# Transformer block: NSA and MLA attention, convolutional gated feed-forward network, RMS norms

A Trainium2 kernel in Tile, and a series of changes to it. Each change is traced through the code, then its result is given.

The kernel keeps most activations feature-major in [128, 1024] tiles and splits the float32 operands of its projections into a high and a low float32r part, so that each of those products is three TensorE matmuls. SBUF tiles share a few tags with fixed slot counts (`s` 37, `h` 10, `w` 3, `wt` 4), and PSUM is split into tags `A`, `B` and `O`, which fill its eight banks. `attend` pipelines score rows, softmax, transposes and value products with a lag of four rows. The feed-forward projections form each 2×2 block product from seven block products, using the sums that `combine`, `Weights` and `prep_down` build. Callbacks queued by `later` are emitted between matmuls by `tick`, and Tile derives all waits from the tracked reads and writes.

## The inputs

The reference program's inputs, by name, type and shape:

~~~text
x: float32 [1, 1024, 1024]
attn_norm: float32 [1, 1024]
w_in: float32 [1, 1024, 1976]
q_norm: float32 [1, 384]
kv_norm: float32 [1, 256]
w_uq: float32 [1, 384, 768]
w_ukv: float32 [1, 256, 1024]
cmp_pos_k: float32 [1, 32, 64]
cmp_pos_v: float32 [1, 32, 64]
cmp_k_w1: float32 [1, 32, 64, 128]
cmp_k_w2: float32 [1, 128, 64]
cmp_v_w1: float32 [1, 32, 64, 128]
cmp_v_w2: float32 [1, 128, 64]
w_o: float32 [1, 1024, 1024]
ffn_norm: float32 [1, 1024]
w_up: float32 [1, 1024, 5632]
conv_w: float32 [1, 3, 5632]
conv_b: float32 [1, 5632]
w_down: float32 [1, 2816, 1024]
final_norm: float32 [1024]
~~~

## The kernel

This version passes the check below. Parts that the changes do not touch are left out, as marked.

~~~python
from contextlib import ExitStack
import numpy as np
import concourse.bass as bass
import concourse.tile as tile
from concourse import mybir
from concourse._compat import with_exitstack
F32 = mybir.dt.float32
F32R = mybir.dt.float32r
AF = mybir.ActivationFunctionType
OP = mybir.AluOpType
AX = mybir.AxisListType.X
PSUM = bass.MemoryType.PSUM
DRAM = bass.MemoryType.DRAM
P = 128
T = 1024
DM = 1024
NQ = T // P
KD = DM // P
RANK_Q, RANK_KV = 384, 256
NF = 2816 // P
EPS = 1e-6
BIG = 1e30
TOP = 3e38
NCMP = 63
MLA_SCALE = 96 ** -0.5
SLOPES = [2.0 ** -(h + 1) for h in range(8)]
C_AN, C_QN, C_KVN, C_FN, C_ON = 0, 8, 11, 13, 21
C_CW, C_CB = 29, 29 + 3 * 2 * NF
C_PK = C_CB + 2 * NF
C_PV = C_PK + 32
C_QS = C_PV + 32
C_SL = C_QS + 4
NPRM = C_SL + 8
NS = 37
NW = 3
NT = 4
NH = 10
WARM = 8
RC, RR = (6, 0), (6, 2)
@with_exitstack
def body(ctx: ExitStack, tc: tile.TileContext, io, out):
    nc = tc.nc
    sb = ctx.enter_context(tc.tile_pool(name="sb", bufs=1))
    ps = ctx.enter_context(tc.tile_pool(name="ps", bufs=1, space=PSUM))
    dr = ctx.enter_context(tc.tile_pool(name="dr", bufs=1, space=DRAM))
    uid = [0]
    def nm(s):
        uid[0] += 1
        return f"{s}{uid[0]}"
    def big(shape, dt=F32, name="s"):
        return sb.tile(shape, dt, name=nm(name), tag="s", bufs=NS)
    def half(shape, dt=F32, name="h"):
        return sb.tile(shape, dt, name=nm(name), tag="h", bufs=NH)
    def const(shape, dt=F32, name="c"):
        return sb.tile(shape, dt, name=name, bufs=1)
    def wide(shape, dt=F32, name="wt"):
        return sb.tile(shape, dt, name=nm(name), tag="wt", bufs=NT)
    def small(shape, tag, bufs, dt=F32):
        return sb.tile(shape, dt, name=nm(tag), tag=tag, bufs=bufs)
    def psA():
        return ps.tile([P, 2, 512], F32, name=nm("A"), tag="A", bufs=2)
    def psB():
        return ps.tile([P, 512], F32, name=nm("B"), tag="B", bufs=3)
# ... lines 64 to 70 left out
    def f(t):
        return t.bitcast(F32)
    def sub(e, o, a, b):
        if e == "dve":
            dve.tensor_tensor(out=o, in0=a, in1=f(b), op=OP.subtract)
        else:
            pool.tensor_tensor(out=o, in0=a, in1=f(b), op=OP.subtract)
    def split(x, he="act", le="pool", new=big):
        hi, lo = new(list(x.shape), F32R, "hi"), new(list(x.shape), F32R, "lo")
        if he == "act":
            act(hi, x, AF.Copy)
        else:
            dve.tensor_copy(hi, x)
        sub(le, lo, x, hi)
        return hi, lo
    def split_g(x, g):
        hi, lo = big(list(x.shape), F32R, "hi"), big(list(x.shape), F32R, "lo")
        act(hi, x, AF.Copy, scale=g)
        dve.scalar_tensor_tensor(lo, x, g, f(hi), op0=OP.mult, op1=OP.subtract)
        return hi, lo
# ... lines 91 to 95 left out
    dve.memset(ones, 1.0)
    def col(c, n=1):
        return prm[:, c:c + n]
    def load_w(ap, shape):
        w = sb.tile(shape, F32, name=nm("w"), tag="w", bufs=NW)
        with tc.issue_after(turn[load]):
            load(w, ap)
        return w
    def halves(t):
        return [t[:, 0:512], t[:, 512:1024]]
    clock, pend = [0], []
    def later(n, fn):
        pend.append((clock[0] + n, fn))
    def tick():
# ... lines 110 to 112 left out
        for _, fn in run_now:
            fn()
    def flush():
        while pend:
            tick()
    turn = {}
    def sumsq(acc, x, first, e=None):
        if first:
            act(acc, x, AF.Square)
            return
        s = big(list(x.shape), name="sq")
        act(s, x, AF.Square)
        (e or pool).tensor_tensor(out=acc, in0=s, in1=acc, op=OP.add)
    def rms_cols(accs, n):
        cs = []
        count = accs[0].shape[-1] // P
        for c in range(0, count, 4):
            w = min(4, count - c)
            b = psB()
            for k in range(w):
                for i, acc in enumerate(accs):
                    step = mm(b[:, k:k + 1], acc[:, (c + k) * P:(c + k + 1) * P], ones[:, 0:1],
                              start=i == 0, stop=i == len(accs) - 1)
                    turn["rms"] = step.ins
            v, t = [small([P, 4], n_, 2)[:, :w] for n_ in ("rmv", "rmt")]
            r = small([P, 4], "rmr", 10)[:, :w]
            dve.tensor_scalar(v, b[:, :w], 1.0 / n, EPS, op0=OP.mult, op1=OP.add)
            act(t, v, AF.Sqrt)
            dve.reciprocal(r, t)
            dve.tensor_tensor(out=t, in0=r, in1=r, op=OP.mult)
            dve.tensor_tensor(out=t, in0=t, in1=v, op=OP.mult)
            dve.tensor_scalar(t, t, -0.5, 1.5, op0=OP.mult, op1=OP.add)
            dve.tensor_tensor(out=r, in0=r, in1=t, op=OP.mult)
            cs += [r[:, k:k + 1] for k in range(w)]
        return cs
    def rms_rows(rs, cs):
        for c in range(0, len(cs), 4):
            w = min(4, len(cs) - c)
            b = psB()
            for k in range(w):
                step = mm(b[:, k * P:(k + 1) * P], cs[c + k].to_broadcast([P, P]), ident, start=True, stop=True)
                turn["rms"] = step.ins
            dve.tensor_copy(rs[:, c * P:(c + w) * P], b[:, :w * P])
    def mm3(outs, wh, wl, hs, ls, start, stop):
        n = len(outs)
        for c in range(n):
            mm(outs[c], wh, hs[c], start=start, stop=False)
            mm(outs[c], wh, ls[c], start=False, stop=False)
        for c in range(n):
            mm(outs[c], wl, hs[c], start=False, stop=stop)
    def evac_scaled(outs, scale, rs, name="z"):
        t = big([P, T], name=name)
        for c in range(2):
            dve.scalar_tensor_tensor(t[:, c * 512:(c + 1) * 512], outs[c], scale, rs[:, c * 512:(c + 1) * 512],
                                     op0=OP.mult, op1=OP.mult)
        return t
    def distance(shape, pattern, base, name, new):
        d = new(shape, name=name)
        pool.iota(d, pattern=pattern, base=base, channel_multiplier=1, allow_small_or_imprecise_dtypes=True)
        return d
    def mask_into(d, op, lim):
        m = big(list(d.shape), name="m")
        pool.tensor_scalar(m, d, lim, BIG, op0=op, op1=OP.mult)
        pool.tensor_tensor(out=d, in0=d, in1=m, op=OP.add)
    M_KC, M_VC, M_KS, M_KW, M_QN, M_CQ, M_CKV = 0, 1, 2, 3, 4, 8, 11
# ... lines 178 to 181 left out
    warm = psB()
    act(sq[:, 0:1], ones[:, 0:1], AF.Copy)
    for _ in range(WARM):
        mm(warm[:, :P], ones, ones, start=True, stop=True)
    def in_turn(dma, dst, src):
# ... lines 187 to 189 left out
        else:
            turn[dma] = dma(dst, src).ins
    def first_weights(m, k0, n, new, new_parts, e, dma):
        t, w = new([P, n, P], name="w0"), new_parts([P, 2, n, P], F32R, "w0p")
        in_turn(dma, t, io["w_in"][m][:, k0:k0 + n])
        def parts():
            act(w[:, 0], t, AF.Copy)
            sub(e, w[:, 1], t, w[:, 0])
# ... lines 198 to 209 left out
        def squares():
            sumsq(sq[:, s], x, k == 0, dve if k > 2 else pool)
# ... lines 212 to 260 left out
    ksw_d = dr.tile([2, P, T], F32, name="kswd")
    qn_d = dr.tile([P, 4, T], F32, name="qnd")
    move(ksw_d[0], ks_t)
    class Dense:
        def __init__(self, ap, done, mw=P):
            self.ap, self.done, self.mw = ap, done, mw
        def prep(self):
            self.w = split(load_w(self.ap, [P, KD, self.mw]), new=wide)
        def run(self):
# ... lines 270 to 287 left out
    def compress(src, pos0, w1n, w2n, put, t0):
        st = {}
        def gather():
# ... lines 291 to 294 left out
            for j in range(2):
                for g in range(2):
                    v = src[64 * g:64 * g + 64, :]
                    for par in range(2):
# ... lines 299 to 302 left out
                        e.tensor_tensor(out=bt[j][64 * par:64 * par + 64, :, g, :], in0=a,
                                        in1=pos[:, :, None].to_broadcast([64, 8, 63]), op=OP.add)
        def first():
            b = psB()
            for j in range(16):
                mm(b[:, :126], st["w1"][j // 8][:, j % 8], st["bt"][j // 8][:, j % 8].rearrange("p g n -> p (g n)"),
                   start=j == 0, stop=j == 15)
            st["hid"] = hid = half([P, 2, 63], name="hid")
            act(hid.rearrange("p g n -> p (g n)"), b[:, :126], AF.Gelu_apprx_tanh)
# ... lines 312 to 331 left out
    q_d = dr.tile([8, 2, 96, T], F32, name="qd")
    k_d = dr.tile([8, 2, 64, T], F32, name="kd")
    kr_d = dr.tile([2, 32, T], F32, name="krd")
    def rotate(t, n):
        w = big([P, T], name="sw")
        dve.stream_shuffle(out=w[:n], in_=t[:n], mask=[(j + 16) % 32 for j in range(32)])
        for c in range(2):
# ... lines 339 to 341 left out
            pool.tensor_tensor(out=t[:n, s], in0=t[:n, s], in1=w[:n, s], op=OP.add)
    def split_rows(t, n, le="dve", new=wide):
        h, l = new([P, T], F32R, "hi"), new([P, T], F32R, "lo")
        act(h[:n], t[:n], AF.Copy)
        (dve if le == "dve" else pool).tensor_tensor(out=l[:n], in0=t[:n], in1=f(h)[:n], op=OP.subtract)
        return h, l
    def done_kw(o):
        t = evac_scaled(o, 1.0, rs_x)
        move(ksw_d[1], t)
# ... lines 351 to 364 left out
        def rope_put():
            for j, t in enumerate(split_rows(kr, 32)):
                move(kr_d[j], f(t)[0:32])
        later(4, rope_k)
    lat = {n: dict(t=[], acc=big([P, T], name="acc"), rs=big([P, T], name="rs" + n)) for n in ("q", "kv")}
    def latent(n, m0, count, rank, gain):
        def done(o):
            L = lat[n]
# ... lines 373 to 377 left out
            def parts():
                L["parts"][i] = split_g(t, col(gain + i))
# ... lines 380 to 384 left out
    def q_tile(r):
        def done(o):
            move(qn_d[:, r], evac_scaled(o, col(C_QS + r), rs_x))
        return Dense(io["w_in"][M_QN + r], done)
    vsw = [big([P, 4, 256], name="vsw") for _ in range(2)]
    class Values:
        def prep(self):
            self.w = [split(load_w(io["w_v"][:, 4 * j:4 * j + 4], [P, 4, 256])) for j in range(2)]
        def run(self):
# ... lines 394 to 405 left out
    def weights(n, ap, kt, w):
        def go(k):
            wts.setdefault(n, []).append(split(load_w(ap[k * P:(k + 1) * P], [P, w])))
        return [lambda k=k: go(k) for k in range(kt)]
# ... lines 410 to 422 left out
    def mask_sel():
        dist["sel"] = d_sel = distance([P, T], [[-1, T]], T - P, "dsel", big)
        mask_into(d_sel, OP.is_lt, 0.0)
# ... lines 426 to 428 left out
    run_items(items)
    def proj(n, m, scale):
        w, L = wts[n], lat[n]
        a = psA()
        o = [a[:, 0], a[:, 1]]
        xs = L["parts"]
        for k in range(len(xs)):
            mm3(o, w[k][0][:, m * P:(m + 1) * P], w[k][1][:, m * P:(m + 1) * P], halves(xs[k][0]), halves(xs[k][1]),
                k == 0, k == len(xs) - 1)
            tick()
        return evac_scaled(o, scale, L["rs"], name="pr")
    vm = [big([P, 2, 512], name="v") for _ in range(4)]
    def mla_value(i):
        b = psB()
        s = slice(i * P, (i + 1) * P)
        ckv = lat["kv"]["parts"]
        for k in range(2):
            wh, wl = wts["kv"][k]
            mm(b, ckv[k][0][:, s], wh[:, 512:1024], start=k == 0, stop=False)
            mm(b, ckv[k][0][:, s], wl[:, 512:1024], start=False, stop=False)
            mm(b, ckv[k][1][:, s], wh[:, 512:1024], start=False, stop=k == 1)
        act(vm[i // 2][:, i % 2], b, AF.Copy, scale=lat["kv"]["rc"][i])
        tick()
    def put_rows(t, dst, m, le, new=wide):
        for j, t in enumerate(split_rows(t, P, le, new)):
            move(dst[2 * m:2 * m + 2, j, 0:64, :], f(t))
    def put_rope(t, m):
        for j, t in enumerate(split_rows(t, P)):
            move(q_d[4 * m:4 * m + 4, j, 64:96, :], f(t))
    for j, fn in enumerate(weights("kv", io["w_ukv"], 2, 1024)):
        later(4 + 3 * j, fn)
    for m in range(4):
        t = proj("q", m, -MLA_SCALE)
        later(1, lambda t=t, m=m: put_rows(t, q_d, m, "pool" if m % 2 else "dve"))
    for m in range(2):
        t = proj("q", 4 + m, -MLA_SCALE)
        later(2, lambda t=t: rotate(t, P))
        later(9, lambda t=t, m=m: put_rope(t, m))
    kd = {}
    def dup(j, g):
        t = sb.tile([P, T], F32, name=nm("kw"), tag="w", bufs=NW)
        for q in range(2):
            load(t[64 * q:64 * q + 64], ksw_d[j][64 * g:64 * g + 64])
        kd[j, g] = split(t)
    for j in range(2):
        for g in range(2):
            later(1 + 3 * g + 10 * j, lambda j=j, g=g: dup(j, g))
    for m in range(4):
        t = proj("kv", m, 1.0)
        later(1, lambda t=t, m=m: put_rows(t, k_d, m, "dve", big))
        mla_value(2 * m)
        mla_value(2 * m + 1)
    flush()
    used = {"act": 0.0, "dve": 0.0}
    def copy_out(o, b, n):
        ca, cd = 0.06 + n * 0.83e-3, 0.08 + n * 1.04e-3
        if used["act"] + ca <= used["dve"] + cd:
            act(o, b, AF.Copy)
            used["act"] += ca
        else:
            dve.tensor_copy(o, b)
            used["dve"] += cd
    class Unit:
        def __init__(self, rows, value, sink):
            self.rows, self.value, self.sink = rows, value, sink
            self.pt = {}
            self.nb = [r["n"] // P for r in rows]
        def products(self, y):
            r = self.rows[y]
            n = r["n"]
            r["seg"] = seg = 1 if n <= 512 else 2
            w = n // seg
            r["a"] = a = psA()
            passes = r["passes"]()
            for j, (lh, rh) in enumerate(passes):
                for s in range(seg):
                    mm(a[:, s, :w], lh, rh[:, s * w:(s + 1) * w], start=j == 0, stop=j == len(passes) - 1)
        def soften(self, y):
            r = self.rows[y]
            n, seg = r["n"], r["seg"]
            r["p"] = p = big([P, n], name="p")
# ... lines 510 to 528 left out
        def values(self, part, parts):
            last = max(self.nb)
            lo, hi = last * part // parts, last * (part + 1) // parts
            if part == 0:
                self.o = ps.tile([P, 512], F32, name=nm("O"), tag="O", bufs=1)
# ... lines 534 to 541 left out
    LAG, PARTS = 4, 3
    def attend(groups):
        rows, pre, at = [], {}, {}
        for group in groups:
            todo = [[(u, y) for y in range(4)] for u, _ in group]
            rest = [r for t in todo[1:] for r in t]
            k = len(rest) // 4
            order = []
            for y in range(4):
                order += [todo[0][y]] + rest[k * y:k * y + k]
            for u, extra in group:
                first = len(rows) + order.index((u, 0))
                final = len(rows) + order.index((u, 3))
                for d, fn in extra:
                    if d == "end":
                        at.setdefault(final + LAG + PARTS + 1, []).append(fn)
                    else:
                        (pre if d <= 0 else at).setdefault(max(0, first + d), []).append(fn)
            rows += order
        end = len(rows)
        n = 0
        while n < end + LAG + PARTS + 1 or any(k >= n for k in at):
            t = rows[n - LAG] if 0 <= n - LAG < end else None
            for fn in pre.pop(n, []):
                fn()
            if n < end:
                u, y = rows[n]
                u.products(y)
            if t:
                t[0].turn(t[1], 0)
            if n < end:
                u.soften(y)
            if t:
                t[0].turn(t[1], 1)
                if t[1] == 3:
                    for part in range(PARTS):
                        at.setdefault(n + 1 + part, []).insert(
                            0, lambda v=t[0], part=part: v.values(part, PARTS))
            for fn in at.pop(n, []):
                fn()
            n += 1
    spill_n = dr.tile([P, 4, T], F32, name="spill_n")
    neg_slope = col(C_SL, 8)
    plan = []
    def nsa_tile(i):
        q = slice(i * P, (i + 1) * P)
        st = {}
        def prep():
            st["tot"] = small([P, 24], "tot", 3)
            st["raw"] = [half([P, 4, P], name="raw") for _ in range(3)]
            st["qn"] = qn = load_w(qn_d[:, :, q], [P, 4, P])
            st["qs"] = qs = wide([P, 2, 4, P], F32R, "qs")
            for g in range(2):
                a, b = slice(64 * g, 64 * g + 64), slice(64 - 64 * g, 128 - 64 * g)
                act(qs[a, g], qn[a], AF.Copy)
                dve.tensor_tensor(out=qs[b, g], in0=qn[a], in1=f(qs)[a, g], op=OP.subtract)
        def cmp_scores():
            b = psB()
            for r in range(4):
                mm(b[:, r * P:(r + 1) * P], st["qn"][:, r], kcb, start=True, stop=True)
            st["s"] = s = half([P, 8, 64], name="sc")
            dve.tensor_tensor(out=s, in0=b.rearrange("p (h n) -> p h n", h=8),
                              in1=dist["cmp"][:, i:i + 1, :].to_broadcast([P, 8, 64]), op=OP.add)
            low = small([P, 8], "lowc", 3)
            dve.tensor_reduce(out=low, in_=s, op=OP.min, axis=AX)
            pool.tensor_tensor(out=s, in0=s, in1=low[:, :, None].to_broadcast([P, 8, 64]), op=OP.subtract)
            pool.tensor_tensor(out=s, in0=s, in1=neg_slope[:, :, None].to_broadcast([P, 8, 64]), op=OP.mult)
        def cmp_exp():
            s = st["s"]
# ... lines 611 to 613 left out
        def cmp_turn():
            b = psB()
            s = st["s"].rearrange("p (r g) n -> p r (g n)", r=4)
            for r in range(4):
                nc.tensor.transpose(b[:, r * P:(r + 1) * P], s[:, r], ident)
            st["tc"] = t = half([P, 512], name="tc")
            copy_out(t, b, 512)
        def cmp_values():
            b = psB()
            mm(b, vcb, st["tc"], start=True, stop=True)
            copy_out(st["raw"][0].rearrange("p r c -> p (r c)"), b, 512)
        def finish():
            b = psB()
            nc.tensor.transpose(b[:24, :P], st["tot"], ident)
            r = small([24, P], "rn", 2)
            dve.tensor_tensor(out=r, in0=b[:24, :P], in1=e1[0:24, q], op=OP.mult)
            dve.reciprocal(r, r)
            if i == 0:
                dve.memset(r[0:8, 0:31], 0.0)
            scr = dr.tile([24, P], F32, name=nm("scr"))
            side(scr, r)
            for br in range(3):
                rb = half([P, 4, P], name="rb")
                for g in range(2):
                    side(rb[64 * g:64 * g + 64], bass.AP(tensor=scr.tensor, offset=scr.offset + (8 * br + 4 * g) * P,
                                                        ap=[[0, 64], [P, 4], [1, P]]))
                o = st["raw"][br]
                pool.tensor_tensor(out=o, in0=o, in1=rb, op=OP.mult)
                if br:
                    pool.tensor_tensor(out=o, in0=o, in1=st["raw"][br - 1], op=OP.add)
            side(spill_n[:, :, q], st["raw"][2])
        def unit(br, rp):
            j = br - 1
            kb, d, v0 = (0, dist["sel"], 0) if br == 1 else (max(0, i - 4), dist["win"], 128)
            n = (i + 1 - kb) * P
            rows = []
            for g in range(2):
                for r in (2 * rp, 2 * rp + 1):
                    h = 4 * g + r
                    def passes(g=g, r=r):
                        return [(st["qs"][:, g, r], kd[j, g][p][:, kb * P:]) for p in range(2)]
                    rows.append(dict(passes=passes, n=n, d=d[:, d.shape[1] - n:], scale=SLOPES[h], total=None, h=h))
            def value(g, k):
                k += kb
                return vsw[k // 4][:, k % 4, v0 + 64 * g:v0 + 64 * g + 64]
            def sink(o):
                copy_out(st["raw"][br][:, 2 * rp:2 * rp + 2, :].rearrange("p r c -> p (r c)"), o, 256)
            u = Unit(rows, value, sink)
            def totals():
                for row in rows:
                    c = 8 * br + row["h"]
                    row["total"] = st["tot"][:, c:c + 1]
            return u, [(-1, totals)]
        us = [unit(1, 0), unit(1, 1), unit(2, 0), unit(2, 1)]
        us[0][1].insert(0, (-8, prep))
        us[0][1].append((1, cmp_scores))
        us[0][1].append((4, cmp_exp))
        us[0][1].append((6, cmp_turn))
        us[0][1].append((8, cmp_values))
        us[3][1].append(("end", finish))
        return us
    for i in range(2, NQ):
        plan += [[u] for u in nsa_tile(i)]
    thin = nsa_tile(0) + nsa_tile(1)
    spill_m = dr.tile([4, P, T], F32, name="spill_m")
    ms = {}
    def mla_mask():
        ms["d"] = big([P, T], name="dmla")
        pool.iota(ms["d"], pattern=[[-1, T]], base=T - P, channel_multiplier=1, allow_small_or_imprecise_dtypes=True)
        pool.tensor_scalar(ms["d"], ms["d"], 0.0, BIG, op0=OP.is_lt, op1=OP.mult)
    ot = [[None, None] for _ in range(KD)]
    final = {}
    def put_ot(k, c, x):
        ot[k][c] = t = big([P, 2, 512], F32R, "ot")
        act(t[:, 0], x, AF.Copy)
        sub("dve", t[:, 1], x, t[:, 0])
    def fetch_ot(k):
        x = load_w(spill_n[:, k - 4] if k >= 4 else spill_m[k], [P, T])
        for c in range(2):
            put_ot(k, c, halves(x)[c])
    def mla_pair(p):
        st = {}
        def prep():
            st["tot"] = small([P, 2, 2, 4], "totm", 2)
            st["raw"] = big([P, T], name="rawm")
            st["k"] = []
            for a in range(2):
                two = [big([P, T], F32R, "kk") for _ in range(2)]
                for j in range(2):
                    load(f(two[j])[0:64], k_d[2 * p + a, j])
                    load(f(two[j])[64:96], kr_d[j])
                st["k"].append(two)
        def unit(u):
            ut = {}
            rows = []
            def queries():
                ut["q"] = qt = wide([P, 2, 2, 2, P], F32R, "qt")
                for a in range(2):
                    for j in range(2):
                        load(f(qt)[0:96, a, j].rearrange("p a b -> p (a b)"),
                             q_d[2 * p + a, j, :, 2 * u * P:(2 * u + 2) * P])
            def totals():
                for y, row in enumerate(rows):
                    i = 2 * u + y % 2
                    row["total"] = st["tot"][:, i // 4, y // 2, i % 4:i % 4 + 1]
                    row["d"] = ms["d"][:, T - row["n"]:]
            for a in range(2):
                for z in range(2):
                    def passes(a=a, z=z):
                        qh, ql = ut["q"][0:96, a, 0, z], ut["q"][0:96, a, 1, z]
                        kh, kl = st["k"][a]
                        return [(qh, kh[0:96]), (qh, kl[0:96]), (ql, kh[0:96])]
                    rows.append(dict(passes=passes, n=(2 * u + z + 1) * P, scale=1.0))
            def value(a, k):
                c = (2 * p + a) * 64
                return vm[k // 2][:, k % 2, c:c + 64]
            def sink(o):
                copy_out(st["raw"][:, 2 * u * P:(2 * u + 2) * P], o, 256)
            return Unit(rows, value, sink), [(-6, queries), (-1, totals)]
        def finish(c):
            b = psB()
            t = slice(c * 512, (c + 1) * 512)
            nc.tensor.transpose(b[:8, :P], st["tot"][:, c].rearrange("p a i -> p (a i)"), ident)
            r = small([8, P], "rn", 2)
            dve.reciprocal(r, b[:8, :P])
            raw = st["raw"][:, t]
            if p == 3:
                b = psB()
                for j in range(4):
                    mm(b[:, j * P:(j + 1) * P], sel[:, j], r, start=True, stop=True)
                dve.tensor_tensor(out=raw, in0=raw, in1=b, op=OP.mult)
            else:
                scr = dr.tile([8, P], F32, name=nm("scm"))
                side(scr, r)
                rb = half([P, 512], name="rbm")
                for a in range(2):
                    side(rb[64 * a:64 * a + 64], bass.AP(tensor=scr.tensor, offset=scr.offset + a * 512,
                                                        ap=[[0, 64], [1, 512]]))
                pool.tensor_tensor(out=raw, in0=raw, in1=rb, op=OP.mult)
            if p < 2:
                side(spill_m[p, :, t], raw)
                return
            final[p, c] = lambda: put_ot(p, c, raw)
        us = [unit(u) for u in (3, 2, 1, 0)]
        us[0][1].insert(0, (-9, prep))
        if p == 0:
            us[0][1].insert(0, (-9, mla_mask))
        us[1][1].append(("end", lambda: finish(1)))
        us[3][1].append(("end", lambda: finish(0)))
        if p == 2:
            for j, k in enumerate((4, 5)):
                us[3][1].append((2 * j + 1, lambda k=k: fetch_ot(k)))
        if p == 3:
            for j, k in enumerate((6, 7, 0, 1)):
                us[j // 2][1].append((2 * (j % 2) + 1, lambda k=k: fetch_ot(k)))
            us[2][1].append((1, lambda: final[2, 1]()))
            us[2][1].append((3, lambda: final[2, 0]()))
            us[3][1].append(("end", lambda: final[3, 1]()))
            us[3][1].append(("end", lambda: final[3, 0]()))
        return us
    for j, u in enumerate(mla_pair(0)):
        plan.append([u] + thin[2 * j:2 * j + 2])
    for p in range(1, 4):
        plan += [[u] for u in mla_pair(p)]
    attend(plan)
    x2_d = dr.tile([KD, P, T], F32, name="x2d")
    order = [4, 5, 6, 7, 0, 1, 2, 3]
    def cut(c):
        return slice(c * 512, (c + 1) * 512)
    def acc3(b, wh, wl, h, l, start, stop, skip=False):
        mm(b, wh, h, start=start, stop=False, skip_group_check=skip)
        mm(b, wh, l, start=False, stop=False, skip_group_check=skip)
        mm(b, wl, h, start=False, stop=stop, skip_group_check=skip)
    class Half:
        def __init__(self, c):
            self.c, self.x, self.pairs, self.parts = c, [], [], {}
            self.sq = half([P, 512], name="sq2")
        def fetch(self, j):
            self.pairs.append(big([P, 2, 512], name="x2"))
            load(self.pairs[j], io["xT"][2 * j * P:(2 * j + 2) * P, cut(self.c)].rearrange("(k p) t -> p k t", k=2))
        def put(self, m, b):
            x = self.pairs[m // 2][:, m % 2]
            dve.tensor_tensor(out=x, in0=b, in1=x, op=OP.add)
            nc.scalar.dma_start(x2_d[m][:, cut(self.c)], x)
            if m < KD - 1:
                sumsq(self.sq, x, m == 0)
            else:
                t = half([P, 512], name="sq")
                act(t, x, AF.Square)
                dve.tensor_tensor(out=self.sq, in0=t, in1=self.sq, op=OP.add)
            self.x.append(x)
        def cols(self):
            self.rc = rms_cols([self.sq], DM)
        def rows(self):
            self.rs = half([P, 512], name="rs2")
            rms_rows(self.rs, self.rc)
        def norm(self, m, split_it=True):
            x = self.x[m]
            dve.scalar_tensor_tensor(x, x, col(C_FN + m), self.rs, op0=OP.mult, op1=OP.mult)
            if split_it:
                if m % 2 == 0:
                    self.parts[m // 2] = [big([P, 2, 512], F32R, n) for n in ("nh", "nl")]
                h, l = [t[:, m % 2] for t in self.parts[m // 2]]
                act(h, x, AF.Copy)
                sub("dve" if m % 2 else "pool", l, x, h)
    h0, h1 = Half(0), Half(1)
    wo_w = []
    def wo_prep(m):
        wo_w.append(split(load_w(io["w_o"][m % KD], [P, KD, P]), le="dve" if m % 2 or m >= KD else "pool", new=wide))
    def wo_tiles(h, ms):
        if ms[-1] % 2 and ms[-1] < KD - 1:
            h.fetch(ms[-1] // 2 + 1)
        ws = [wo_w.pop(0) for _ in ms]
        bs = [psB() for _ in ms]
        for ks in (order[:-1], order[-1:]):
            for m, b, (wh, wl) in zip(ms, bs, ws):
                for k in ks:
                    acc3(b, wh[:, k], wl[:, k], ot[k][h.c][:, 0], ot[k][h.c][:, 1],
                         k == order[0], k == order[-1])
                    tick()
        for m, b in zip(ms, bs):
            h.put(m, b)
    hid_d = [dr.tile([P, T], F32, name=nm("hidd")) for _ in range(NF)]
    def conv(m, x, o, n):
        w = [col(C_CW + j * 2 * NF + m) for j in range(3)]
        later(n, lambda: act(o, x, AF.Identity, bias=col(C_CB + m), scale=w[2]))
        later(n + 3, lambda: dve.scalar_tensor_tensor(o[:, 1:], x[:, :T - 1], w[1], o[:, 1:], op0=OP.mult, op1=OP.add))
        later(n + 6, lambda: dve.scalar_tensor_tensor(o[:, 2:], x[:, :T - 2], w[0], o[:, 2:], op0=OP.mult, op1=OP.add))
    def gated(m, xg, xu, gate_first):
        g, u = [big([P, T], name="hc") for _ in range(2)]
        conv(m, xg, g, 4 if gate_first else 7)
        conv(NF + m, xu, u, 8 if gate_first else 3)
        def product():
            act(g, g, AF.Silu)
            h = big([P, T], name="hid")
            pool.tensor_tensor(out=h, in0=g, in1=u, op=OP.mult)
            move(hid_d[m], h)
        later(15, product)
    combined = {}
    def combine(name, j):
        x0, x1 = h0.pairs, h1.pairs
        o, a, b = {"t3": lambda: (x1[2 + j], x1[2 + j], x1[j]), "t1": lambda: (x1[j], x1[j], x0[j]),
                   "t2": lambda: (x0[j], x0[j], x1[2 + j]), "t4": lambda: (x0[2 + j], x0[2 + j], x0[j])}[name]()
        dve.tensor_tensor(out=o, in0=a, in1=b, op=OP.add if name == "t2" else OP.subtract)
        combined[name, j] = split(o, le="pool" if j else "dve")
    def tokens(name, k):
        if name[0] == "t":
            h, l = combined[name, k // 2]
        else:
            h, l = (h0, h1)[int(name[2]) - 1].parts[k // 2 + 2 * (int(name[1]) - 1)]
        return h[:, k % 2], l[:, k % 2]
    class Weights:
        def __init__(self, m):
            self.m, self.sums = m, {}
        def fetch(self, tag="w", bufs=NW):
            g, u = [sb.tile([P, KD, P], F32, name=nm("w"), tag=tag, bufs=bufs) for _ in range(2)]
            load(g, io["w_up"][self.m])
            load(u, io["w_up"][NF + self.m])
            self.blocks = dict(a11=g[:, 0:4], a12=g[:, 4:8], a21=u[:, 0:4], a22=u[:, 4:8])
        def get(self, n):
# ... lines 874 to 877 left out
            x, y = self.get(a), self.get(b)
            self.blocks[n] = t = half([P, 4, P], name="ws")
            e.tensor_tensor(out=t, in0=x, in1=y, op=op)
            return t
        def parts(self, j, new):
            x = self.get(("a11", "s2", "a12", "s3", "s1", "a22", "s4")[j])
            t = new([P, 2, 4, P], F32R, "wp")
# ... lines 885 to 892 left out
    class Pair:
        def __init__(self, m):
            self.m, self.w, self.ops, self.early = m, Weights(m), {}, {}
            self.b = self.c = None
        def fetch_early(self):
            self.we = Weights(self.m)
            self.we.fetch("s", NS)
        def prep_early(self):
            for j in (6, 3):
                self.early[j] = self.we.parts(j, big)
        def run_early(self):
            self.q = big([P, 2, 512], name="q")
            a = psA()
            for i, j in enumerate((6, 3)):
                block_product(a[:, i], self.early[j], j, True, True)
            act(self.q, a, AF.Copy)
        def prep(self, j):
            if j == 0:
                self.w.fetch()
            self.ops[j] = self.w.parts(j, big if j % 2 else wide)
# ... lines 913 to 923 left out
            def add(x, y, z=o):
                dve.tensor_tensor(out=x, in0=z, in1=y, op=OP.add)
                return x
# ... lines 927 to 951 left out
    EARLY = 3
    pairs = [Pair(m) for m in range(NF)]
    steps = [(p, j) for p in pairs for j in range(7) if p.m >= EARLY or j not in (6, 3)]
    AHEAD = 6
    F0, F1 = 1, 4
    def prep(n):
        if n < len(steps):
            steps[n][0].prep(steps[n][1])
    KF = NF // 2
    LOADS, PARTS_AHEAD, HELD, SKEW = 4, 2, 3, 2
# ... lines 962 to 974 left out
        def get(n, ap):
            live[n, k] = t = half([P, 512], name=n)
            load(t, ap)
# ... lines 978 to 996 left out
        def tt(e, o, a, op, b):
            e.tensor_tensor(out=o, in0=a, in1=b, op=op)
# ... lines 999 to 1037 left out
    def banks(name):
        if name in "614":
            return [psB() for _ in range(3)] + [ps.tile([P, 512], F32, name=nm("O"), tag="O", bufs=1)]
        a = [psA(), psA()]
        return [a[m // 2][:, m % 2] for m in range(4)]
    def block_tiles(name):
        res[name] = [big([P, 2, 512], name=name) for _ in range(2)]
    def at(name, m):
        return res[name][m // 2][:, m % 2]
    def x2_into(t, m, c):
        load(t, x2_d[m:m + 2, :, cut(c)].rearrange("k p t -> p k t"))
    def sum_into(e, o, a, b):
        e.tensor_tensor(out=o, in0=a, in1=b, op=OP.add)
    def plus_x2(name, j, m, c):
        t = load_w(x2_d[m:m + 2, :, cut(c)].rearrange("k p t -> p k t"), [P, 2, 512])
        sum_into(pool, res[name][j], res[name][j], t)
    class Out:
        def __init__(self):
            self.sq = half([P, 512], name="sq3")
            self.first = True
        def add(self, x):
            if self.first:
                act(self.sq, x, AF.Square)
            else:
                t = half([P, 512], name="sq")
                act(t, x, AF.Square)
                sum_into(pool, self.sq, t, self.sq)
            self.first = False
# ... lines 1066 to 1075 left out
    def after(name):
# ... lines 1077 to 1084 left out
        elif name == "1":
# ... lines 1086 to 1090 left out
            for j in range(2):
                sum_into(dve, res["c12"][j], res["p6"][j], res["p5"][j])
                later(2 + 4 * j, lambda j=j: sum_into(dve, res["c11"][j], res["c11"][j], res["p1"][j]))
        elif name == "7":
            for m in range(4):
                sum_into(dve, at("p6", m), b[m], at("p6", m))
            for j in range(2):
                later(2 + 4 * j, lambda j=j: sum_into(dve, res["c21"][j], res["c21"][j], res["p6"][j]))
                later(4 + 4 * j, lambda j=j: sum_into(dve, res["p5"][j], res["p5"][j], res["p6"][j]))
                later(16 + 4 * j, lambda j=j: plus_x2("p5", j, 4 + 2 * j, 1))
                later(48 + 4 * j, lambda j=j: plus_x2("c12", j, 2 * j, 1))
            outs[0] = Out()
            for m in range(4):
                later(30 + 2 * m, lambda m=m: outs[0].add(at("c11", m)))
        elif name == "4":
            for m in range(4):
                sum_into(dve, at("c21", m), b[m], at("c21", m))
            for m in range(4):
                later(2 + 2 * m, lambda m=m: outs[0].add(at("c21", m)))
            later(14, lambda: res.update(rc=rms_cols([outs[0].sq], DM)))
            def rows():
                res["rs"] = big([P, 512], name="rs3")
                rms_rows(res["rs"], res["rc"])
            later(20, rows)
            for m in range(KD):
                later(20 + 2 * m, lambda m=m: finish("c11" if m < 4 else "c21", m % 4, m, slice(0, 512), res["rs"], 0))
            outs[1] = Out()
            for m in range(4):
                later(12 + 2 * m, lambda m=m: outs[1].add(at("p5", m)))
    def finish(name, j, m, s, rs, c):
        x = at(name, j)[:, s]
        dve.scalar_tensor_tensor(x, x, col(C_ON + m), rs, op0=OP.mult, op1=OP.mult)
        if m % 2:
            move(out[(m - 1) * P:(m + 1) * P, cut(c)][:, s].rearrange("(k p) t -> p k t", k=2), res[name][j // 2][:, :, s])
    def tail():
        held = [ops.pop(("3", k)) for k in range(KF - HELD, KF)]
        b = acc.pop("3")
        rc, rs = {}, {}
        def rows(t):
            rs[t] = half([P, 256], name="rst")
            rms_rows(rs[t], rc[t])
        def cols(t):
            rc[t] = rms_cols([outs[1].sq[:, t * 256:(t + 1) * 256], sq[t]], DM)
        sq = {}
        for t in range(2):
            s = slice(t * 256, (t + 1) * 256)
            for m in (0, 2, 1, 3):
                w = slice(m * P, (m + 1) * P)
                for i, (a, x) in enumerate(held):
                    acc3(b[m][:, s], a[:, 0, w], a[:, 1, w], x[:, 0, s], x[:, 1, s], False, i == HELD - 1, True)
                y = at("c12", m)[:, s]
                sum_into(dve, y, b[m][:, s], y)
                q = half([P, 256], name="sq")
                act(q, y, AF.Square)
                if m < 3:
                    sum_into(dve, outs[1].sq[:, s], q, outs[1].sq[:, s])
                sq[t] = q
                if t == 1 and m == 2:
                    cols(0)
        rows(0)
        cols(1)
        for t in range(2):
            s = slice(t * 256, (t + 1) * 256)
            if t:
                rows(1)
            for m in range(KD):
                finish("c12" if m < 4 else "p5", m % 4, m, s, rs[t], 1)
    h1.fetch(0)
    wo_prep(0)
    wo_prep(1)
    wo_tiles(h1, [0, 1])
    wo_prep(2)
    for m in range(2, KD):
        wo_prep(m + 1)
        wo_tiles(h1, [m])
    later(6, h1.cols)
    later(12, h1.rows)
    for m in range(KD):
        later(14 + m, lambda m=m: h1.norm(m, m >= 4))
    for j in range(2):
        later(24 + 2 * j, lambda j=j: combine("t3", j))
    h0.fetch(0)
    for m in range(KD):
        if m < KD - 1:
            wo_prep(KD + m + 1)
        if 0 <= m - F0 < EARLY:
            pairs[m - F0].fetch_early()
        if 0 <= m - F1 < EARLY:
            pairs[m - F1].prep_early()
        wo_tiles(h0, [m])
    later(4, h0.cols)
    later(8, h0.rows)
    for m in range(KD):
        later(9 + m, lambda m=m: h0.norm(m))
    for i, n in enumerate(("t1", "t2", "t4")):
        for j in range(2):
            later(18 + 6 * i + 2 * j, lambda n=n, j=j: combine(n, j))
    for m in range(EARLY):
        pairs[m].run_early()
    for n in range(AHEAD):
        prep(n)
    for n, (p, j) in enumerate(steps):
        prep(n + AHEAD)
        if n == len(steps) - 4:
            for i in range(LOADS):
                fetch_down(i)
        p.run(j)
    for i in range(PARTS_AHEAD):
        prep_down(i)
    for i, (name, k) in enumerate(down):
        fetch_down(i + LOADS)
        prep_down(i + PARTS_AHEAD)
        if i >= len(down) - HELD:
            continue
        if k == 0:
            before(name)
            acc[name] = banks(name)
        a, b = ops.pop((name, k))
        for m in range(4):
            w = slice(m * P, (m + 1) * P)
            acc3(acc[name][m], a[:, 0, w], a[:, 1, w], b[:, 0], b[:, 1], k == 0, k == KF - 1, name == "3")
            tick()
        if k == KF - 1:
            after(name)
    flush()
    tail()
def layout(inputs):
    a = {k: np.asarray(v) for k, v in inputs.items()}
    f4 = np.float32
    def cols(v):
        return np.asarray(v, f4).reshape(-1, P).T
# ... lines 1222 to 1229 left out
    def ktiles(m):
        return m.reshape(-1, P, m.shape[1]).transpose(1, 0, 2)
# ... lines 1232 to 1274 left out
    d["rope"] = np.stack([np.tile(np.concatenate([c, c]), (4, 1)), np.tile(np.concatenate([-s, s]), (4, 1))], 1)
    return {k: np.ascontiguousarray(v, f4) for k, v in d.items()}
def kernel(**inputs):
# ... lines 1278 to 1281 left out
    io = {n: nc.dram_tensor(f"in_{n}", a.shape, F32, kind="ExternalInput").ap() for n, a in arrays.items()}
    out = nc.dram_tensor("out_t", (DM, T), F32, kind="ExternalOutput").ap()
# ... lines 1284 to 1288 left out
~~~

## The check

Each version is built for the chip and then run in the instruction-level simulator with its race detector on. The run must end, and the outputs must be finite and agree with the reference within bounds. A version can fail by a data race (a PSUM bank conflict among them), a semaphore race, a deadlock, NaN or inf, wrong values, a read of memory that it has not written, or a refusal by the build. The simulator fills memory that was never written with NaN and refuses most reads of bytes that still belong to an earlier tile. Tile gives a tile its slot at its first write; tiles of one tag take their slots in the order in which the code first writes them, while other ready work may be reordered; a deadlock over slots is found when the kernel is built.

## Change 1, to the kernel above

~~~diff
--- before.py
+++ after.py
@@ -818,8 +818,8 @@
                 sub("dve" if m % 2 else "pool", l, x, h)
     h0, h1 = Half(0), Half(1)
     wo_w = []
-    def wo_prep(m):
-        wo_w.append(split(load_w(io["w_o"][m % KD], [P, KD, P]), le="dve" if m % 2 or m >= KD else "pool", new=wide))
+    def wo_prep(m, new=wide):
+        wo_w.append(split(load_w(io["w_o"][m % KD], [P, KD, P]), le="dve" if m % 2 or m >= KD else "pool", new=new))
     def wo_tiles(h, ms):
         if ms[-1] % 2 and ms[-1] < KD - 1:
             h.fetch(ms[-1] // 2 + 1)
@@ -853,7 +853,7 @@
     def combine(name, j):
         x0, x1 = h0.pairs, h1.pairs
         o, a, b = {"t3": lambda: (x1[2 + j], x1[2 + j], x1[j]), "t1": lambda: (x1[j], x1[j], x0[j]),
-                   "t2": lambda: (x0[j], x0[j], x1[2 + j]), "t4": lambda: (x0[2 + j], x0[2 + j], x0[j])}[name]()
+                   "t2": lambda: (x1[2 + j], x1[2 + j], x0[j]), "t4": lambda: (x0[2 + j], x0[2 + j], x1[2 + j])}[name]()
         dve.tensor_tensor(out=o, in0=a, in1=b, op=OP.add if name == "t2" else OP.subtract)
         combined[name, j] = split(o, le="pool" if j else "dve")
     def tokens(name, k):
~~~

The change gives `wo_prep` a `new` parameter that defaults to `wide`, and makes `combine` put `t2` in `x1[2 + j]` and form `t4` from it there. Two things are to be checked: whether `x1[2 + j]` is overwritten only after every reader of its `t3` value is done, and whether `t1` and `t4` read the intended contents of `x0[j]`, `x0[2 + j]` and `x1[2 + j]`.

`combine("t3", j)` is queued at `24 + 2 * j` ahead of the `h0` loop, whose eight `wo_tiles` calls tick eight times each. It writes `x1[2 + j]`, and the `split` behind it reads that tile twice, once in `act` for `hi` and once in `sub` for `lo`. Products take `combined["t3", j]`, never `x1`. The `t2` add is emitted later, and Tile holds its write behind those two reads. It reads and writes `x1[2 + j]` at the same elements, so writing in place is safe.

The last `h0.norm` is queued at 16, `t1` at 18 and 20, `t2` at 24 and 26, `t4` at 30 and 32. `t1` reads `x1[j]` and the normalised `x0[j]`, and of the `x0` and `x1` tiles it writes only `x1[j]`. `t2` then forms the `t3` value plus `x0[j]`. `t4` takes `x0[2 + j]`, untouched since its norm, minus `x1[2 + j]`, which now holds `t2`. That is the difference the products need. `x0[j]` now retires after `t2` and `x1[2 + j]` after `t4`, where it was the other way round, so tag `s` holds as many tiles as before. Every `wo_prep` call passes one argument, so `new` stays `wide`.

Verdict: it passes the check.

Result: the version passed the check.

## Change 2, to the kernel above

~~~diff
--- before.py
+++ after.py
@@ -36,6 +36,7 @@
 NT = 4
 NH = 10
 WARM = 8
+FIRST = 1
 RC, RR = (6, 0), (6, 2)
 @with_exitstack
 def body(ctx: ExitStack, tc: tile.TileContext, io, out):
@@ -139,10 +140,9 @@
             dve.tensor_scalar(v, b[:, :w], 1.0 / n, EPS, op0=OP.mult, op1=OP.add)
             act(t, v, AF.Sqrt)
             dve.reciprocal(r, t)
-            dve.tensor_tensor(out=t, in0=r, in1=r, op=OP.mult)
+            dve.scalar_tensor_tensor(t, r, -0.5, r, op0=OP.mult, op1=OP.mult)
             dve.tensor_tensor(out=t, in0=t, in1=v, op=OP.mult)
-            dve.tensor_scalar(t, t, -0.5, 1.5, op0=OP.mult, op1=OP.add)
-            dve.tensor_tensor(out=r, in0=r, in1=t, op=OP.mult)
+            dve.scalar_tensor_tensor(r, t, 1.5, r, op0=OP.add, op1=OP.mult)
             cs += [r[:, k:k + 1] for k in range(w)]
         return cs
     def rms_rows(rs, cs):
~~~

The change adds a constant `FIRST` and rewrites the refinement step in `rms_cols` with two `scalar_tensor_tensor` calls in place of three of its four instructions. Two things are to be checked: whether the new sequence still computes `r * (1.5 - 0.5 * v * r * r)` with the operands in the order used, and whether the last instruction may write `r` while reading it as `in1`.

`split_g` shows the operand order: `dve.scalar_tensor_tensor(lo, x, g, f(hi), op0=OP.mult, op1=OP.subtract)` is `x * g - hi`, so `op0` joins `in0` and the scalar, and `op1` joins that result and `in1`. The first new line therefore gives `t = (r * -0.5) * r`. The kept `tensor_tensor` makes it `-0.5 * r * r * v`. The last line gives `(t + 1.5) * r`, which is `r * (1.5 - 0.5 * v * r * r)`. Multiplying by -0.5 earlier only changes sign and exponent.

In the last instruction `r` is both output and `in1`, over the same `[P, w]` slice with `w` at most 4. Each output element needs only its own elements of `t` and `r`, so none is overwritten before its use. `t` passes between consecutive VectorE instructions. The Trainium skill's page "VectorE: DVE Perf Modes" says such a read needs a semaphore despite the DRAIN, and Tile emits it from the tracked access. The columns in `cs` are slices of `r` that later readers wait for. No line reads `FIRST`.

Verdict: it passes the check.

Result: the version passed the check.

## Change 3, to the kernel above

~~~diff
--- before.py
+++ after.py
@@ -1117,11 +1117,15 @@
             outs[1] = Out()
             for m in range(4):
                 later(12 + 2 * m, lambda m=m: outs[1].add(at("p5", m)))
+            for m in (2, 3):
+                later(20 + m, lambda m=m: act(at("p5", m), at("p5", m), AF.Copy, scale=col(C_ON + 4 + m)))
     def finish(name, j, m, s, rs, c):
         x = at(name, j)[:, s]
         dve.scalar_tensor_tensor(x, x, col(C_ON + m), rs, op0=OP.mult, op1=OP.mult)
         if m % 2:
-            move(out[(m - 1) * P:(m + 1) * P, cut(c)][:, s].rearrange("(k p) t -> p k t", k=2), res[name][j // 2][:, :, s])
+            put_out(m - 1, c, s, res[name][j // 2][:, :, s])
+    def put_out(m, c, s, y):
+        move(out[m * P:(m + 2) * P, cut(c)][:, s].rearrange("(k p) t -> p k t", k=2), y)
     def tail():
         held = [ops.pop(("3", k)) for k in range(KF - HELD, KF)]
         b = acc.pop("3")
@@ -1178,17 +1182,17 @@
         if 0 <= m - F1 < EARLY:
             pairs[m - F1].prep_early()
         wo_tiles(h0, [m])
+    for n in range(AHEAD):
+        prep(n)
     later(4, h0.cols)
     later(8, h0.rows)
     for m in range(KD):
         later(9 + m, lambda m=m: h0.norm(m))
-    for i, n in enumerate(("t1", "t2", "t4")):
+    for i, n in enumerate(("t2", "t1", "t4")):
         for j in range(2):
             later(18 + 6 * i + 2 * j, lambda n=n, j=j: combine(n, j))
     for m in range(EARLY):
         pairs[m].run_early()
-    for n in range(AHEAD):
-        prep(n)
     for n, (p, j) in enumerate(steps):
         prep(n + AHEAD)
         if n == len(steps) - 4:
~~~

The change pre-scales two `p5` blocks, factors `put_out` out of `finish`, issues the first `prep` calls before `run_early`, and runs `t2` before `t1`. Two things are to be checked: whether each `p5` block is multiplied by its `C_ON` column exactly once before it is stored, and whether `combine` for `t1` reads `x0[j]` with the contents it needs.

`tail` calls `finish("c12" if m < 4 else "p5", m % 4, m, s, rs[t], 1)` for all eight `m`. At `m` 6 and 7 it multiplies `at("p5", 2)` and `at("p5", 3)` by `col(C_ON + m)`. The new `act` in `after("4")` has already multiplied these two blocks by `col(C_ON + 4 + m)` with `m` 2 and 3, the same columns 6 and 7. `flush()` precedes `tail()`, so both multiplications apply. `outs[1].add` squares the blocks at 16 and 18, before the `act` at 22 and 23, so the row factor does not divide the second gain out. Features 768 to 1023 of the second token half are stored with the gain squared.

`combine` still writes `t2` into `x0[j]`, now at 18 and 20. `t1`, at 24 and 26, reads that sum where it needs the normalised `x0[j]`, a second fault. Neither fault stops the run. The error of `t1` enters before the squares and is normalised with them, while the second gain acts on the stored rows undiminished, so where that gain is large it dominates the comparison.

Verdict: it gives wrong values.

Result: the version gave wrong values.

~~~text
output 0 (1, 1024, 1024): relative error 1.124e+01 (under 2e-2 is asked for); farthest at (0, 822, 967): 4631.0712890625 for 51.15703201293945
~~~

## Change 4, on top of change 1

This one passes the check and is taken as given; later changes start from it.

~~~diff
--- before.py
+++ after.py
@@ -36,6 +36,7 @@
 NT = 4
 NH = 10
 WARM = 8
+FIRST = 1
 RC, RR = (6, 0), (6, 2)
 @with_exitstack
 def body(ctx: ExitStack, tc: tile.TileContext, io, out):
@@ -139,10 +140,9 @@
             dve.tensor_scalar(v, b[:, :w], 1.0 / n, EPS, op0=OP.mult, op1=OP.add)
             act(t, v, AF.Sqrt)
             dve.reciprocal(r, t)
-            dve.tensor_tensor(out=t, in0=r, in1=r, op=OP.mult)
+            dve.scalar_tensor_tensor(t, r, -0.5, r, op0=OP.mult, op1=OP.mult)
             dve.tensor_tensor(out=t, in0=t, in1=v, op=OP.mult)
-            dve.tensor_scalar(t, t, -0.5, 1.5, op0=OP.mult, op1=OP.add)
-            dve.tensor_tensor(out=r, in0=r, in1=t, op=OP.mult)
+            dve.scalar_tensor_tensor(r, t, 1.5, r, op0=OP.add, op1=OP.mult)
             cs += [r[:, k:k + 1] for k in range(w)]
         return cs
     def rms_rows(rs, cs):
@@ -152,6 +152,8 @@
             for k in range(w):
                 step = mm(b[:, k * P:(k + 1) * P], cs[c + k].to_broadcast([P, P]), ident, start=True, stop=True)
                 turn["rms"] = step.ins
+            if rs is None:
+                return b[:, :w * P]
             dve.tensor_copy(rs[:, c * P:(c + w) * P], b[:, :w * P])
     def mm3(outs, wh, wl, hs, ls, start, stop):
         n = len(outs)
@@ -473,12 +475,6 @@
     for j in range(2):
         for g in range(2):
             later(1 + 3 * g + 10 * j, lambda j=j, g=g: dup(j, g))
-    for m in range(4):
-        t = proj("kv", m, 1.0)
-        later(1, lambda t=t, m=m: put_rows(t, k_d, m, "dve", big))
-        mla_value(2 * m)
-        mla_value(2 * m + 1)
-    flush()
     used = {"act": 0.0, "dve": 0.0}
     def copy_out(o, b, n):
         ca, cd = 0.06 + n * 0.83e-3, 0.08 + n * 1.04e-3
@@ -586,10 +582,15 @@
     def nsa_tile(i):
         q = slice(i * P, (i + 1) * P)
         st = {}
+        def fetch():
+            st["qn"] = half([P, 4, P], name="qn")
+            load(st["qn"], qn_d[:, :, q])
         def prep():
             st["tot"] = small([P, 24], "tot", 3)
             st["raw"] = [half([P, 4, P], name="raw") for _ in range(3)]
-            st["qn"] = qn = load_w(qn_d[:, :, q], [P, 4, P])
+            if "qn" not in st:
+                st["qn"] = load_w(qn_d[:, :, q], [P, 4, P])
+            qn = st["qn"]
             st["qs"] = qs = wide([P, 2, 4, P], F32R, "qs")
             for g in range(2):
                 a, b = slice(64 * g, 64 * g + 64), slice(64 - 64 * g, 128 - 64 * g)
@@ -666,6 +667,8 @@
             return u, [(-1, totals)]
         us = [unit(1, 0), unit(1, 1), unit(2, 0), unit(2, 1)]
         us[0][1].insert(0, (-8, prep))
+        if i == 2:
+            us[0][1].insert(0, (-8, fetch))
         us[0][1].append((1, cmp_scores))
         us[0][1].append((4, cmp_exp))
         us[0][1].append((6, cmp_turn))
@@ -775,6 +778,16 @@
         plan.append([u] + thin[2 * j:2 * j + 2])
     for p in range(1, 4):
         plan += [[u] for u in mla_pair(p)]
+    plan[0][0][1].pop(0)[1]()
+    first = plan[0][0][1].pop(0)[1]
+    for m in range(4):
+        t = proj("kv", m, 1.0)
+        later(1, lambda t=t, m=m: put_rows(t, k_d, m, "dve", big))
+        if m == FIRST:
+            first()
+        mla_value(2 * m)
+        mla_value(2 * m + 1)
+    flush()
     attend(plan)
     x2_d = dr.tile([KD, P, T], F32, name="x2d")
     order = [4, 5, 6, 7, 0, 1, 2, 3]
@@ -1117,18 +1130,19 @@
             outs[1] = Out()
             for m in range(4):
                 later(12 + 2 * m, lambda m=m: outs[1].add(at("p5", m)))
+            for m in (2, 3):
+                later(20 + m, lambda m=m: act(at("p5", m), at("p5", m), AF.Copy, scale=col(C_ON + 4 + m)))
     def finish(name, j, m, s, rs, c):
         x = at(name, j)[:, s]
         dve.scalar_tensor_tensor(x, x, col(C_ON + m), rs, op0=OP.mult, op1=OP.mult)
         if m % 2:
-            move(out[(m - 1) * P:(m + 1) * P, cut(c)][:, s].rearrange("(k p) t -> p k t", k=2), res[name][j // 2][:, :, s])
+            put_out(m - 1, c, s, res[name][j // 2][:, :, s])
+    def put_out(m, c, s, y):
+        move(out[m * P:(m + 2) * P, cut(c)][:, s].rearrange("(k p) t -> p k t", k=2), y)
     def tail():
         held = [ops.pop(("3", k)) for k in range(KF - HELD, KF)]
         b = acc.pop("3")
         rc, rs = {}, {}
-        def rows(t):
-            rs[t] = half([P, 256], name="rst")
-            rms_rows(rs[t], rc[t])
         def cols(t):
             rc[t] = rms_cols([outs[1].sq[:, t * 256:(t + 1) * 256], sq[t]], DM)
         sq = {}
@@ -1147,19 +1161,24 @@
                 sq[t] = q
                 if t == 1 and m == 2:
                     cols(0)
-        rows(0)
+        rs[0] = rms_rows(None, rc[0])
         cols(1)
         for t in range(2):
             s = slice(t * 256, (t + 1) * 256)
             if t:
-                rows(1)
-            for m in range(KD):
+                rs[1] = rms_rows(None, rc[1])
+            r = half([P, 256], name="rst")
+            act(r, rs[t], AF.Copy)
+            y = res["p5"][1][:, :, s]
+            pool.tensor_tensor(out=y, in0=y, in1=r[:, None, :].to_broadcast([P, 2, 256]), op=OP.mult)
+            for m in range(KD - 2):
                 finish("c12" if m < 4 else "p5", m % 4, m, s, rs[t], 1)
+            put_out(KD - 2, 1, s, y)
     h1.fetch(0)
     wo_prep(0)
     wo_prep(1)
+    wo_prep(2, big)
     wo_tiles(h1, [0, 1])
-    wo_prep(2)
     for m in range(2, KD):
         wo_prep(m + 1)
         wo_tiles(h1, [m])
@@ -1178,17 +1197,17 @@
         if 0 <= m - F1 < EARLY:
             pairs[m - F1].prep_early()
         wo_tiles(h0, [m])
+    for n in range(AHEAD):
+        prep(n)
     later(4, h0.cols)
     later(8, h0.rows)
     for m in range(KD):
         later(9 + m, lambda m=m: h0.norm(m))
-    for i, n in enumerate(("t1", "t2", "t4")):
+    for i, n in enumerate(("t2", "t1", "t4")):
         for j in range(2):
             later(18 + 6 * i + 2 * j, lambda n=n, j=j: combine(n, j))
     for m in range(EARLY):
         pairs[m].run_early()
-    for n in range(AHEAD):
-        prep(n)
     for n, (p, j) in enumerate(steps):
         prep(n + AHEAD)
         if n == len(steps) - 4:
~~~

## Change 5, on top of change 4

~~~diff
--- before.py
+++ after.py
@@ -1197,17 +1197,17 @@
         if 0 <= m - F1 < EARLY:
             pairs[m - F1].prep_early()
         wo_tiles(h0, [m])
-    for n in range(AHEAD):
-        prep(n)
     later(4, h0.cols)
     later(8, h0.rows)
     for m in range(KD):
         later(9 + m, lambda m=m: h0.norm(m))
-    for i, n in enumerate(("t2", "t1", "t4")):
+    for i, n in enumerate(("t1", "t2", "t4")):
         for j in range(2):
             later(18 + 6 * i + 2 * j, lambda n=n, j=j: combine(n, j))
     for m in range(EARLY):
         pairs[m].run_early()
+    for n in range(AHEAD):
+        prep(n)
     for n, (p, j) in enumerate(steps):
         prep(n + AHEAD)
         if n == len(steps) - 4:
~~~

The change moves the first `AHEAD` calls of `prep` back behind `run_early` and schedules `combine` in the order `t1`, `t2`, `t4`. Two things are to be checked: whether `t2` and `t4` read the intended values of `x0` and `x1` after `t1` has written `x1[j]`, and whether the new order of first writes under tags `s`, `h`, `wt` and `w` leaves every tile a slot.

`t1`, at 18 and 20, reads `x1[j]` and `x0[j]`, and of the `x0` and `x1` tiles it writes only `x1[j]`. `t2`, at 24 and 26, reads `x1[2 + j]`, still the `t3` value, and the unchanged `x0[j]`. `t4`, at 30 and 32, reads the normalised `x0[2 + j]` and `x1[2 + j]`, now `t2`. Neither takes `x1[j]`.

The six `prep` steps are (0,0), (0,1), (0,2), (0,4), (0,5), (1,0). Four are even and fill `wt`'s four slots, whose `w_o` parts were last read by `wo_tiles(h0, [6])` and `wo_tiles(h0, [7])`. In `w`, pair 0's two tiles are finished before (1,0) loads. The odd two take `s` after `run_early` has exchanged six `early` tiles for three `q`; the passing version it starts from held them beside the six. Each `t1` or `t2` adds two `s` tiles and retires one, `x1[j]` after them or `x0[j]` before them, so these four calls peak at plus four, against plus five with `t2` first. Each `t4` retires `x1[2 + j]`, adds two and then retires `x0[2 + j]`, and peaks at plus five in both orders. `h` holds at most four sums of pair 0, `sq2` and `rs2`, six of ten.

Verdict: it passes the check.

Result: the version passed the check.

## Change 6, on top of change 4

~~~diff
--- before.py
+++ after.py
@@ -1143,6 +1143,9 @@
         held = [ops.pop(("3", k)) for k in range(KF - HELD, KF)]
         b = acc.pop("3")
         rc, rs = {}, {}
+        def rows(t):
+            rs[t] = half([P, 256], name="rst")
+            rms_rows(rs[t], rc[t])
         def cols(t):
             rc[t] = rms_cols([outs[1].sq[:, t * 256:(t + 1) * 256], sq[t]], DM)
         sq = {}
@@ -1161,7 +1164,7 @@
                 sq[t] = q
                 if t == 1 and m == 2:
                     cols(0)
-        rs[0] = rms_rows(None, rc[0])
+        rows(0)
         cols(1)
         for t in range(2):
             s = slice(t * 256, (t + 1) * 256)
~~~

The change restores `rows` in `tail` and uses it for the first half, so `rs[0]` becomes an SBUF tile while `rs[1]` stays the PSUM result of `rms_rows`. Two things are to be checked: whether tag `h` has a slot for the extra `rst` tile among the tiles then live, and whether `rs[0]` is fully written before the `act` copy and `finish` read it.

At `rows(0)` the loop over `held` is finished and `cols(0)` has been emitted, so `sq[0]` has no further reader. The lines of `tail` from there on touch these `h` tiles only: `outs[1].sq` and `sq[1]`, both for `cols(1)`, the new `rst` in `rs[0]`, and one `r` per half. Three are live at `cols(1)`, then `rs[0]` and the first `r`, then the second `r`. `NH` is 10, and every other `h` tile has its last access earlier in code order, so each first write finds a slot. The `psB` tile of `rows(0)` is free after its copy.

`rc[0]` holds 256 // 128 = 2 columns, so `w` is 2. The two matmuls fill `b[:, 0:256]`, and `dve.tensor_copy(rs[:, c * P:(c + w) * P], b[:, :w * P])` covers the whole `[P, 256]` tile. The copy is emitted before `act(r, rs[t], AF.Copy)` and before each `finish`, and Tile makes both wait on that write. GpSimd reads `y` and `r`, both in SBUF.

Verdict: it passes the check.

Result: the version passed the check.
